# A change to a kernel

A Trainium2 kernel in raw Bass. Each change is traced through the code before it is run; then its result is given, and at the end why.

## The inputs

From the reference program:

~~~python
D_MODEL = 1024
BATCH = 1
SEQ = 1024
DEPTH = 1
PLE_DIM = 256
MLA_HEADS = 8
QK_NOPE = 64
QK_ROPE = 32
V_HEAD = 64
Q_LORA = 384
KV_LORA = 256
ROPE_THETA = 10000.0
Q_BLOCK = 128
SSM_WIDTH = 512
SSM_GROUP = 16
SSM_GROUPS = SSM_WIDTH // SSM_GROUP
SSM_STATE = 64
DT_MIN = 1e-3
DT_MAX = 1e-1
D_FF = 2816
LN_EPS = 1e-5
RMS_EPS = 1e-6
ALPHA = (2.0 * DEPTH) ** 0.25
BETA = (8.0 * DEPTH) ** -0.25
MLA_WIDTH = MLA_HEADS * V_HEAD
SPLIT_POINTS = (Q_LORA,
                Q_LORA + KV_LORA,
                Q_LORA + KV_LORA + QK_ROPE,
                Q_LORA + KV_LORA + QK_ROPE + SSM_WIDTH,
                Q_LORA + KV_LORA + QK_ROPE + SSM_WIDTH + D_MODEL)
IN_COLS = Q_LORA + KV_LORA + QK_ROPE + SSM_WIDTH + 2 * D_MODEL
_first_inputs = first_inputs
_narrow_inputs = first_inputs
CTX_LEN = 256
GRID_W = 64
N_MIXERS = 4
BRANCH_W = D_MODEL // 2
MIX_W = N_MIXERS * BRANCH_W
HEAD_DIM = 64
N_HEADS_A = BRANCH_W // HEAD_DIM
A_CONV = 4
RG_C = 8.0
B_CONV = 3
def setup_inputs(seed=0):
    out = dict(first_inputs(seed))
    for name, value in second_inputs(seed + 1).items():
        if name != "x":
            out[name + "_2"] = value
    return out
def setup_inputs(seed=0):
    import zlib
    import numpy as np
    out = dict(_drawn_inputs(seed))
    spreads = {}
    factors = {'ctx_2': 64.0,
     'c_ctx_2': 64.0,
     'mod_b_2': 8.0,
     'norm_g_2': 8.0,
     'a_wr_2': 64.0,
     'a_br_2': 64.0,
     'a_wi_2': 52.696,
     'a_bi_2': 64.0,
     'a_lam_2': 40.088,
     'b_conv_2': 3.737,
     'c_conv_2': 25.252,
     'c_ln_g_2': 200.0,
     'c_ln_b_2': 200.0,
     'c_pw_2': 7.765,
     'c_pw_b_2': 200.0,
     'd_w_2': 4.682,
     'd_b_2': 200.0,
     'd_scale_2': 31.169,
     'a_conv_2': 8.0}
    for name, (base, spread) in spreads.items():
        noise = np.random.default_rng([zlib.crc32(name.encode()), seed]).standard_normal(out[name].shape)
        drawn = base * np.exp(spread * noise) if base else spread * noise
        out[name] = __import__('jax').numpy.asarray(drawn.astype(out[name].dtype))
    for name, factor in factors.items():
        out[name] = (out[name] * factor).astype(out[name].dtype)
    return out
~~~

## The kernel

This version passes the check below. Parts that the changes do not touch are left out, as marked.

~~~python
import itertools
import numpy as np
import concourse.bass as bass
from concourse import mybir
from concourse.alu_op_type import AluOpType as ALU
F32 = mybir.dt.float32
F32R = mybir.dt.float32r
I32 = mybir.dt.int32
ACT = mybir.ActivationFunctionType
AX = mybir.AxisListType
ALPHA = 2.0 ** 0.25
LN_EPS = 1e-5
RMS_EPS = 1e-6
SCALE = (64 + 32) ** -0.5
MAGIC = 12582912.0
NRAW, NSPLIT, NHS, NTMP = 3, 5, 5, 5
KB = 1024
LNS = ("ln1", "ln2", "ln3", "ln4")
POOLW = (2, 4, 8, 16)
LATENTS = ((1, 0), (2, 0), (0, 0), (3, 0), (4, 0), (1, 1), (2, 1), (0, 1), (5, 0), (3, 1), (4, 1), (5, 1))
# ... lines 21 to 26 stand in the diff
        self.sem, self.step, self.n, self.at, self.strict = sem, step, 0, {}, False
    def inc(self, *event):
        self.n += self.step
        self.at[event] = self.n
        return self.sem, self.step
    def same(self, *event):
        self.at[event] = self.n
    def __call__(self, *event):
        return self.sem, self.at[event] if self.strict else self.at.get(event, 0)
class Queue:
    def __init__(self, engine):
        self.do, self.seen = engine, {}
    def wait_ge(self, *events):
        for sem, value in events:
            if value > self.seen.get(sem.name, 0):
                self.seen[sem.name] = value
                self.do.wait_ge(sem, value)
class Silent:
    def wait_ge(self, *a, **k):
        return self
    then_inc = matmul = transpose = activation = tensor_tensor = tensor_scalar = wait_ge
    scalar_tensor_tensor = tensor_copy = memset = tensor_tensor_scan = reciprocal = wait_ge
    tensor_reduce = dma_start = wait_ge
class Ring:
    def __init__(self, n):
        self.n, self.at, self.ends, self.slot, self.before = n, 0, {}, {}, {}
# ... lines 53 to 57 left out
    def take(self, use, *ends):
        i = self.at % self.n
        self.at += 1
        self.slot[use], self.before[use] = i, self.ends.get(i, ())
        self.ends[i] = ends
        return i
# ... lines 64 to 67 left out
class Units:
    def __init__(self, kinds):
        self.kinds, self.taken, self.halved, self.left = kinds, 0, 0, set()
        self.limit = len(kinds)
    def take(self):
        self.taken += 1
        return self.taken - 1
# ... lines 75 to 79 left out
    def next_half(self):
        while self.halved < self.limit:
            n = self.halved
            if n >= NRAW and self.kinds[n - NRAW] == "raw" and n - NRAW not in self.left:
                return None
            if self.kinds[n] == "split":
                if self.before(n) >= 0 and self.before(n) not in self.left:
# ... lines 87 to 93 left out
def group3(out, pairs, first=True, last=True):
    flat = [p for (lh, ll), (rh, rl) in pairs for p in ((lh, rh), (lh, rl), (ll, rh))]
    return [(out, l, r, first and i == 0, last and i == len(flat) - 1) for i, (l, r) in enumerate(flat)]
def group(out, pairs, first=True, last=True):
    return [(out, l, r, first and i == 0, last and i == len(pairs) - 1) for i, (l, r) in enumerate(pairs)]
def build(nc, t, plan):
# ... lines 100 to 106 left out
    ac = signal("activation_done", 1)
# ... lines 108 to 214 left out
    banks, tmps, misc = Ring(7), Ring(NTMP), Ring(2)
# ... lines 216 to 275 left out
    def tensor(e):
# ... lines 277 to 282 left out
        def mms(items):
            for out, l, r, first, last in items:
                done = d.matmul(out, l, r, start=first, stop=last)
# ... lines 286 to 290 left out
        def release(u):
            w.left.add(u)
            mm.same("unit", u)
        def product8(u, h, use, tag, pair=xs_pair, beside=False, within=False):
            if h == 1 and not beside:
                flush()
            e.wait_ge(w_hi(u), w_lo(u), *banks.free(use))
            for k in range(8):
                if within and k == 4:
                    hook()
                e.wait_ge(ac("xs", tag, k, h), ve("xs", tag, k, h))
                done = mms(group3(bank(*use), [(blk(u, 128 * k), pair(k, h))], first=k == 0, last=k == 7))
            done.then_inc(*mm.inc(*use))
            if (h == 0 or beside) and within is False:
                hook()
# ... lines 306 to 332 left out
        def merge_norm(h):
            mean, var = ("ln2", "mean", h), ("ln2", "var", h)
            banks.take(mean, (ve, "ln2", "mean", h))
            e.wait_ge(ve("ones"), ve("ln2", "sum", 7, h), *banks.free(mean))
            mms([(bank(*mean), ones[:], HELD[:, h, :], True, True)]).then_inc(*mm.inc(*mean))
            yield
            banks.take(var, (ac, "rs", "ln2", h))
            e.wait_ge(ve("ln2", "sqs", 7, h), *banks.free(var))
            mms([(bank(*var), ones[:], squares("ln2", 0, h), True, True)]).then_inc(*mm.inc("ln2", "var", 7, h))
            yield
        def mod_turn(m):
            use = ("mt", m)
            banks.take(use, (ve, "mt", m))
            e.wait_ge(ac("mod", m), dma("const")("cols"), *banks.free(use))
            trs([(bank(*use)[:, 4 * j:4 * j + 4], HELD[0:4, m % 2, 128 * j:128 * j + 128], ident[0:4, 0:4])
                 for j in range(4)]).then_inc(*mm.inc(*use))
        def mod_unit(n):
            m, q = divmod(n, 4)
            if q == 0 and m:
                mod_turn(m - 1)
                e.wait_ge(ac("mod", m - 1))
            u = w.take()
            e.wait_ge(w_hi(u), w_lo(u), ac("cvs"), ve("cvs"))
            mms([(PS[0:4, 7, :], CVS[:, 2 * q + k, :], blk(u, 512 * k, 512)[r], q + k + r == 0, q + k + r == 5)
                 for k in range(2) for r in range(2)]).then_inc(*mm.inc("mod", n))
            release(u)
# ... lines 359 to 377 stand in the diff
                at_ = [divmod(len(fs) * m + q, 8) for q in range(len(fs))]
                e.wait_ge(*banks.free(use))
                for j, _ in at_:
                    e.wait_ge(w_hi(us[j]), w_lo(us[j]))
                for f in fs:
                    e.wait_ge(ac(name, "hs", f, h), ve(name, "hs", f, h))
                mms(group3(bank(*use), [(blk(us[j], 128 * i), (HS[:, f % NHS, 0, half(h)], HS[:, f % NHS, 1, half(h)]))
                                        for f, (j, i) in zip(fs, at_)])).then_inc(*mm.inc(*use))
            def drop(g, us, m):
                n = len(GROUPS[g])
                for j, u in enumerate(us):
# ... lines 389 to 396 stand in the diff
                        mods += 1
                for g in range(4):
                    if fi == (4, 8, 12, 16)[g]:
                        us, n = [], len(GROUPS[g])
                        for m in range(8):
                            while 8 * len(us) < n * (m + 1):
                                us.append(w.take())
                            for h in range(2):
                                down_one(g, us, m, h)
                            drop(g, us, m)
            us = [w.take() for _ in GROUPS[4]]
            for m in range(8):
                down_one(4, us, m, 0)
                if m == 1 and with_mod:
                    mod_turn(5)
            side = norm(name, 0)
            for m in range(8):
                down_one(4, us, m, 1)
                hook()
                drop(4, us, m)
            flush()
            side = norm(name, 1)
        def latents():
            us = {i: w.take() for i in (1, 2, 0, 3, 4, 5)}
            for n, (i, h) in enumerate(LATENTS):
                use = ("lat", i, h)
# ... lines 423 to 426 left out
                for k in range(8):
# ... lines 428 to 430 left out
                    done = mms(group3(bank(*use), [(blk(us[i], 128 * k), xs_pair(k, h))], first=k == 0, last=k == 7))
# ... lines 432 to 440 left out
        def u_rows():
            us = [w.take() for _ in range(4)]
            for p in range(2):
# ... lines 444 to 446 left out
                for j, u in enumerate(us):
# ... lines 448 to 451 left out
                    for s in rows:
# ... lines 453 to 458 left out
                        mms(group3(bank("ub", s), pairs, first=j == 0, last=j == 3)).then_inc(*mm.inc("ub", j, s))
# ... lines 460 to 463 left out
        def taps(c):
# ... lines 465 to 468 left out
            for j2 in range(2):
# ... lines 470 to 474 left out
                for par, use in enumerate(uses):
                    rows, ps, items = slice(64 * par, 64 * par + 64), bank(*use)[0:16], []
                    for j in range(2):
                        gp, o = 4 * c + 2 * j2 + j, 256 * j
                        items += group(ps[:, o + 112:o + 240], pair(rows, 0, gp, 0, 8), last=False)
                        items += group(ps[:, o + 112:o + 128], pair(rows, 1, gp, 8, 9), first=False)
                        items += group(ps[:, o:o + 112], pair(rows, 1, gp, 1, 8))
# ... lines 482 to 490 left out
                 for j in range(4)]).then_inc(*mm.inc(*use))
        def bt_turn(c):
            for i in range(2):
                use = ("bt", c, i)
                banks.take(use, (ac, *use))
                e.wait_ge(ve("bt", c // 2), *banks.free(use))
                trs([(bank(*use)[:, 128 * j:128 * j + 128], BT[:, 4 * c + 2 * i + j // 2, j % 2].rearrange("p s c -> p (s c)"),
                      ident[:]) for j in range(4)]).then_inc(*mm.inc(*use))
        def states(c):
            for i in range(2):
                use = ("s", c, i)
                banks.take(use, (ac, *use))
                e.wait_ge(ac("ubt", 7), ac("bt", c, 1), *banks.free(use))
                for j in range(2):
                    gp = (4 * c + 2 * i + j) % 16
                    for r in range(2):
                        o = 128 * (2 * j + r)
                        for par in range(2):
                            done = mms([(bank(*use)[64 * par:64 * par + 64, o:o + 128],
                                         BW[c % 2][:, 2 * i + j, r, 64 * par:64 * par + 64], UB[:, 2 * gp + par, :], True, True)])
                done.then_inc(*mm.inc(*use))
        def state_inputs():
            for c in range(4):
                taps(c)
                for _ in range((4, 3, 3, 1)[c]):
                    yield
            for q in range(2):
# ... lines 518 to 530 stand in the diff
                    use = ("zk", g8, par)
                    banks.take(use, (ac, *use))
                    e.wait_ge(dma("km")("km"), ac("ubt", 7), *banks.free(use))
                    mms([(bank(*use)[:, 128 * j:128 * j + 128], UB[:, 8 * g8 + 2 * j + par, :], KM[:, 8 * g8 + 2 * j + par, :],
                          True, True) for j in range(4)]).then_inc(*mm.inc(*use))
                yield
        def state_outputs():
            for g8 in range(4):
                uses = [("zs", g8, par) for par in range(2)]
                for use in uses:
                    banks.take(use, (ve, *use))
                    e.wait_ge(ve("sr", 127, 0), ve("sr", 127, 1), dma(f"cz{g8}")("cz", 1), *banks.free(use))
                both = []
                for par, use in enumerate(uses):
                    rows, items = slice(64 * par, 64 * par + 64), []
                    for j in range(4):
                        gp, pairs = 4 * g8 + j, []
                        for r in range(2):
                            pairs.append((S[rows, gp, r, :], CZ[g8][0][rows, r, j, :]))
                            pairs.append((S[rows, 16 + gp, r, :], CZ[g8][1][rows, r, j, :]))
                        items += group(bank(*use)[:, 128 * j:128 * j + 128], pairs)
                    both.append(items)
                for item in zip(*both):
                    done = mms(item)
                done.then_inc(*mm.inc("zs", g8))
        def z_turn(m):
            for s4 in range(2):
# ... lines 558 to 566 left out
        def gate_products():
            parts = state_inputs()
            for i in range(16):
# ... lines 570 to 573 left out
                for h in range(2):
# ... lines 575 to 577 left out
                    for k in range(8):
                        if k == 4:
                            next(parts, None)
                        done = mms(group3(bank(*use), [(blk(u, 128 * k), xs_pair(k, h))], first=k == 0, last=k == 7))
# ... lines 582 to 593 left out
        def context_rows():
            for ct in range(4):
# ... lines 596 to 598 left out
                mms(group(bank(*use)[:, 0:256], [(raw(u, 128 * k, 128), CX[:, k, :]) for k in range(8)])).then_inc(*mm.inc(*use))
# ... lines 600 to 725 left out
        def merge():
            nonlocal side
            def out_product(u, m, h):
                use = ("wo", m, h)
                banks.take(use, (ve, *use))
                product8(u, h, use, "mh", pair=mh_pair, beside=h == 1, within=m in (3, 6) and h == 1 or None)
# ... lines 732 to 748 left out
        def embed():
            nonlocal side
            first = {name: w.take() for name in EMBED_UNITS}
            again = {name: w.take() for name in EMBED_UNITS[:5]}
            for n, (m, h) in enumerate(EMBED):
                us = first if n < 12 else again
# ... lines 755 to 760 left out
                product8(us[m], h, use, "ln3", beside=True, within=n in (1, 2, 8, 9, 10, 12) or None)
# ... lines 762 to 771 left out
        def plane(ct, *names):
            us = [w.take() for _ in names]
            for h in range(2):
                for u, (name, sig, end) in zip(us, names):
                    use = (name, ct, h)
                    banks.take(use, (sig, end, ct, h))
                    product8(u, h, use, "h")
# ... lines 779 to 787 left out
        def first_planes():
# ... lines 789 to 791 left out
            for h in range(2):
                if h:
                    banks.skip()
                for i, (u, (name, sig, end)) in enumerate(zip(us, names)):
# ... lines 796 to 798 left out
                    for k in range(8):
# ... lines 800 to 802 left out
                        done = mms(group3(bank(*use), [(blk(u, 128 * k), xs_pair(k, h))], first=k == 0, last=k == 7))
# ... lines 804 to 806 left out
                    elif i in (1, 3):
# ... lines 808 to 848 left out
        def outputs():
            nonlocal side
            def ab_pass(ms):
                for m in ms:
                    u = w.take()
                    for h in range(2):
                        use = ("ab", m, h)
                        banks.take(use, (ve, *use))
                        product8(u, h, use, "ab", beside=True)
# ... lines 858 to 892 left out
            for m in range(4, 8):
# ... lines 894 to 900 left out
                mms(group3(bank(*use), [(blk(us[m // 2], c + 128 * k), xs_pair(k, 1)) for k in range(4)], first=False)).then_inc(
# ... lines 902 to 930 left out
        banks.ends[7] = ((ac, "mod", 5),)
# ... lines 932 to 949 left out
    def scalar(e):
# ... lines 951 to 963 left out
        def halves():
            while (n := w.next_half()) is not None:
                e.wait_ge(loaded(n))
                if w.before(n) >= 0:
                    e.wait_ge(mm("unit", w.before(n)))
                act(WS[:, n % NSPLIT, 0, :], raw(n), ACT.Copy).then_inc(*w_hi.inc(n))
        def release(*us):
            w.left.update(us)
            halves()
# ... lines 973 to 1006 left out
        def ffn(name, with_mod):
            nonlocal side
            mods = 0
            def up(fis):
                us = {fi: (w.take(), w.take()) for fi in fis}
                for h in range(2):
                    for fi in fis:
                        beside_product(h)
                        beside_product(h)
                        use1, use2 = (name, "s1", fi, h), (name, "s2", fi, h)
                        tmps.take(use1, (ve, name, "mul", fi, h))
                        e.wait_ge(mm(name, "up1", fi, h), *tmps.free(use1))
                        act(tmp(*use1), bank(name, "up1", fi, h), ACT.Silu).then_inc(*ac.inc(name, "silu", fi, h))
                        tmps.take(use2, (ve, name, "hs", fi, h))
                        e.wait_ge(ve(name, "mul", fi, h), *hs_free(name, fi))
                        act(HS[:, fi % NHS, 0, half(h)], tmp(*use2), ACT.Copy).then_inc(*ac.inc(name, "hs", fi, h))
                        if h:
                            release(*us[fi])
            def mod_unit(n):
                m, q = divmod(n, 4)
                w.left.add(w.take())
# ... lines 1028 to 1032 left out
                halves()
            def drop(g, us, m):
                n = len(GROUPS[g])
                for j, u in enumerate(us):
                    if u not in w.left and 8 * (j + 1) <= n * (m + 1):
                        release(u)
            for fi in range(22):
                if fi != 1:
                    up([0, 1] if fi == 0 else [fi])
                if with_mod and fi:
# ... lines 1043 to 1054 left out
            for m in range(8):
                hook()
                drop(4, us, m)
                if m == 1 and not with_mod:
# ... lines 1059 to 1061 left out
            if not with_mod:
# ... lines 1063 to 1123 left out
                    e.wait_ge(mm("tp", c, j2), dma(f"kmd{c % 2}")("st", c - 2, 7) if c > 1 else dma("spill_x")("x"))
                    act(TP[c % 2][:, 4 * j2 + par:4 * j2 + par + 3:2, :],
                        bank("tp", c, j2, par)[0:16].rearrange("p (g k) -> p g k", g=2)[:, :, 0:240],
                        ACT.Copy).then_inc(*ac.inc("tp", c, j2, par))
        def u_turn(g4):
            e.wait_ge(mm("ubt", g4), mm("tp", 3, 1), dma("ca1")("st", 3, 1))
            act(UB[:, 4 * g4:4 * g4 + 4, :], bank("ubt", g4).rearrange("p (g k) -> p g k", k=128), ACT.Copy).then_inc(
                *ac.inc("ubt", g4))
        def bt_turn(c):
            for i in range(2):
                e.wait_ge(mm("bt", c, i), mm("s", c - 2, 1) if c > 1 else mm("ubt", 7))
                act(BW[c % 2][:, 2 * i:2 * i + 2], bank("bt", c, i).rearrange("p (g r k) -> p g r k", r=2, k=128),
                    ACT.Copy).then_inc(*ac.inc("bt", c, i))
        def states(c):
            d_ = c // 4
            for i in range(2):
                dg = 4 * c + 2 * i
                v = bank("s", c, i).rearrange("p (g r k) -> p g r k", r=2, k=128)
                e.wait_ge(mm("s", c, i), mm("bt", c, 1))
                act(S[:, dg:dg + 2, :, 1 - d_:128 - d_], v[:, :, :, d_:127 + d_], ACT.Copy).then_inc(*ac.inc("s", c, i))
        def state_inputs():
            for c in range(4):
                taps(c)
                for _ in range((4, 3, 3, 1)[c]):
                    yield
            for q in range(2):
# ... lines 1150 to 1162 stand in the diff
                    e.wait_ge(mm("zk", g8, 1))
                    act(z_part(g8, par), bank("zk", g8, par).rearrange("p (g s c) -> p g s c", s=8, c=16), ACT.Copy).then_inc(
                        *ac.inc("zk", g8, par))
                yield
        def state_outputs():
            for g8 in range(4):
                for par in range(2):
                    z = z_part(g8, par)
                    e.wait_ge(ve("zs", g8, par))
                    act(z, z, ACT.Gelu_apprx_tanh).then_inc(*ac.inc("gelu", g8, par))
        def z_turns():
            for m in range(4):
                e.wait_ge(mm("zt", m, 0), mm("zs", 3))
                act(ZT[:, m, :].rearrange("p (k s) -> p s k", s=8)[:, 0:4, :],
                    bank("zt", m, 0).rearrange("p (s k) -> p s k", k=128), ACT.Copy).then_inc(*ac.inc("zt", m, 0))
                e.wait_ge(ac("zt", m, 0), ve("zt", m, 1))
                act(ZTH[:, m, :], ZT[:, m, :], ACT.Copy).then_inc(*ac.inc("zts", m))
                if m == 2:
                    for k in range(8):
                        use = ("sq", "cx", k // 2)
                        if k % 2 == 0:
                            tmps.take(use, (mm, "sq", "cx", 0, k + 1))
                        e.wait_ge(dma("cx")("cx"), *tmps.free(use))
                        act(tmp(*use)[:, 256 * (k % 2):256 * (k % 2) + 256], CX[:, k, :], ACT.Square).then_inc(
                            *ac.inc("sq", "cx", 0, k))
                yield
# ... lines 1189 to 1261 left out
        def attention():
# ... lines 1263 to 1325 left out
            def exps(n):
# ... lines 1327 to 1330 left out
                elif n < 2:
# ... lines 1332 to 1412 left out
        def embed():
            nonlocal side
            first = {name: w.take() for name in EMBED_UNITS}
            again = {name: w.take() for name in EMBED_UNITS[:5]}
            halves()
# ... lines 1418 to 1422 left out
            def gate(n):
                m, h = EMBED[n]
                us, use = first if n < 12 else again, ("pg", m, h)
# ... lines 1426 to 1428 left out
                if h == 1 or m < 4:
                    w.left.add(us[m])
                if n in (3, 11, 15):
                    w.left.add(us["ab"[m // 4]])
                w.limit = w.taken + 4 if n == 15 else len(plan)
                halves()
# ... lines 1435 to 1442 left out
            w.left.update((first[3], first["a"]))
            w.limit = first["b"] + 1
            halves()
# ... lines 1446 to 1468 left out
        def gates(n, ct):
            for s in range(2):
                for q, (dst, name) in enumerate(((RG, "a_br"), (GG, "a_bi"))):
# ... lines 1472 to 1474 left out
                    elif ct:
# ... lines 1476 to 1496 left out
        def mixer():
            for ct in range(4):
# ... lines 1499 to 1538 left out
                else:
# ... lines 1540 to 1543 left out
                    halves()
# ... lines 1545 to 1665 left out
        for h in range(2):
            for k in range(8):
                if k % 4 == 0:
                    w.limit = 2 * h + k // 4 + 1
                    halves()
# ... lines 1671 to 1673 left out
        halves()
# ... lines 1675 to 1691 left out
    def vector(e):
# ... lines 1693 to 1696 left out
        def ts(out, a, s1, s2, op0, op1=None):
            if op1 is None:
# ... lines 1699 to 1714 left out
        def halves():
            while (n := w.next_half()) is not None:
                e.wait_ge(w_hi(n))
                tt(WS[:, n % NSPLIT, 1, :], raw(n), WS[:, n % NSPLIT, 0, :].bitcast(F32), ALU.subtract).then_inc(*w_lo.inc(n))
        def release(*us):
            w.left.update(us)
            halves()
# ... lines 1722 to 1726 left out
        def norm_add(name, i, h, src, ready, held, order=range(8)):
# ... lines 1728 to 1731 left out
            elif i > 1:
# ... lines 1733 to 1793 left out
        def ffn(name, with_mod, scale, held):
# ... lines 1795 to 1798 left out
            def up(fis):
                us = {fi: (w.take(), w.take()) for fi in fis}
                for h in range(2):
                    for fi in fis:
                        beside_product(h)
                        beside_product(h)
                        use1, use2 = (name, "s1", fi, h), (name, "s2", fi, h)
                        e.wait_ge(ac(name, "silu", fi, h), mm(name, "up3", fi, h), *tmps.free(use2))
                        tt(tmp(*use2), tmp(*use1), bank(name, "up3", fi, h), ALU.mult).then_inc(*ve.inc(name, "mul", fi, h))
                        e.wait_ge(ac(name, "hs", fi, h), ve(name, "mul", fi, h))
                        low(HS[:, fi % NHS, 1, half(h)], tmp(*use2), HS[:, fi % NHS, 0, half(h)]).then_inc(*ve.inc(name, "hs", fi, h))
                        if h:
                            release(*us[fi])
# ... lines 1812 to 1821 left out
            def drop(g, us, m):
                n = len(GROUPS[g])
                for j, u in enumerate(us):
                    if u not in w.left and 8 * (j + 1) <= n * (m + 1):
                        release(u)
            for fi in range(22):
                if fi != 1:
                    up([0, 1] if fi == 0 else [fi])
                if fi == 0:
                    scale()
                if with_mod and fi:
# ... lines 1833 to 1845 left out
            for m in range(8):
                down_one(4, m, 0)
                if m == 1 and with_mod:
# ... lines 1849 to 1958 left out
        def ssm_steps():
# ... lines 1960 to 1978 left out
            def exponential(z, ex, em1, n, r, q, width=32):
# ... lines 1980 to 2011 left out
                if em1 is not None:
# ... lines 2013 to 2193 left out
                e.wait_ge(ve("kr0", 0))
            tt(HELD[64:96, 0, :], rope[64:96, half(h)], CS0[64:96, half(h)], ALU.mult).then_inc(*ve.inc("kra", h))
            tt(HELD[64:96, 1, :], rope[96:128, half(h)], CS0[96:128, half(h)], ALU.mult).then_inc(*ve.inc("krb", h))
            e.wait_ge(ve("kra", h), ve("krb", h))
            tt(rope[64:96, half(h)], HELD[64:96, 0, :], HELD[64:96, 1, :], ALU.add).then_inc(*ve.inc("kr1", h))
            tt(rope[96:128, half(h)], HELD[64:96, 0, :], HELD[64:96, 1, :], ALU.add).then_inc(*ve.inc("kr0", h))
        def glu():
            rstd("cx", 0, HELD[:, 0, :], width=256)
            for k in range(8):
                e.wait_ge(ve("rs", "cx", 0), ve("gc", 1))
                stt(CX[:, k, :], CX[:, k, :], GC[:, 1, k:k + 1], HELD[:, 0, 0:256], ALU.mult, ALU.mult).then_inc(*ve.inc("cxy", k))
            for j in range(2):
                u = w.take()
                for m in (2 * j, 2 * j + 1):
                    for h in range(2):
                        x = tmp("glu", m, h)
                        e.wait_ge(ac("glu", m, h), ac("zt", m, 0), ve("zt", m, 1))
                        tt(x, x, ZT[:, m, half(h)], ALU.mult).then_inc(*ve.inc("glm", m, h))
                        e.wait_ge(ac("zg", m, h), ve("glm", m, h))
                        low(ZG[:, 1, m, half(h)], x, ZG[:, 0, m, half(h)]).then_inc(*ve.inc("zg", m, h))
                release(u)
                rope_k(j)
        def ssm_rows(j):
            u = w.take()
            for m in (2 * j, 2 * j + 1):
                for h in range(2):
# ... lines 2220 to 2226 stand in the diff
            d.memset(VK[:, :, 259:262], 0.0).then_inc(*ve.inc("vkp", 1))
            for ct in range(4):
                u = w.take()
                for n in range(2):
                    o, x = 3 * n, KX[n][:, ct]
                    e.wait_ge(ac("vk", ct), ve("vkp", 1), mm("glu", 3, 1))
                    ts(x, VK[:, ct, o:o + 256], col("a_conv", 16 * n + ct), None, ALU.mult).then_inc(*ve.inc("kx0", n, ct, 0))
                    for j in range(1, 4):
                        e.wait_ge(ve("kx0", n, ct, j - 1))
                        stt(x, VK[:, ct, o + j:o + j + 256], col("a_conv", 16 * n + 4 * j + ct), x, ALU.mult, ALU.add).then_inc(
                            *ve.inc("kx0", n, ct, j))
                    ve.same("kx", n, ct)
                release(u)
            ssm_rows(0)
            for n in range(2):
                e.wait_ge(ac("cgt", 3, n, 1), mm("cgt", 3, n, 1))
                tt(KG[n][:], KG[n][:], KX[n][:], ALU.mult).then_inc(*ve.inc("kg", n))
            ssm_rows(1)
            for n in range(2):
                e.wait_ge(ac("kexp", n, 3), ac("ktanh", n, 3))
                stt(KR[n][:], KX[n][:], 1.0, KR[n][:], ALU.add, ALU.mult).then_inc(*ve.inc("kv1", n))
                e.wait_ge(ve("kv1", n))
                ts(KX[n][:], KR[n][:], -1.0, 1.0, ALU.mult, ALU.add).then_inc(*ve.inc("kv2", n))
                e.wait_ge(ve("kv2", n))
                stt(KR[n][:], KR[n][:], 2.0, KR[n][:], ALU.subtract, ALU.mult).then_inc(*ve.inc("kv3", n))
            def split(name, dst, i0, n):
# ... lines 2253 to 2271 left out
        def attention():
# ... lines 2273 to 2305 left out
                tt(x, x, ps[64:128, 0:256], ALU.add).then_inc(*ve.inc("ot0", j))
                e.wait_ge(ve("ot0", j))
                tt(x, x, ps[0:64, 256:512], ALU.mult).then_inc(*ve.inc("ot", j))
            def row_max(n):
                mx, nb, _, _ = stat(n)
                e.wait_ge(mm("sc", n))
                d.tensor_reduce(mx, PS[:, 2 + 2 * (n % 2):4 + 2 * (n % 2), :], AX.XY, ALU.max).then_inc(*ve.inc("mx", n))
                e.wait_ge(ve("mx", n))
                ts(nb, mx, -SCALE, None, ALU.mult).then_inc(*ve.inc("nb", n))
            def normal(n):
                _, _, sm, ri = stat(n)
                e.wait_ge(ac("ex", n))
                d.reciprocal(ri, sm).then_inc(*ve.inc("ri", n))
                e.wait_ge(ve("ri", n), dma("const")("cols"))
                if n > 3:
                    e.wait_ge(mm("val", n // 2 - 2))
                ts(weight(n), ident[:], ri, None, ALU.mult).then_inc(*ve.inc("wt", n))
            def turn_out(n):
                p, o = (n // 2) % 2, 128 * (n % 2)
                for g in range(2):
                    e.wait_ge(ac("pt", n, g))
                    low(PT[:, p, 1, 4 * g:4 * g + 4, o:o + 128], PS[:, 6 + g, :].rearrange("p (k q) -> p k q", q=128),
                        PT[:, p, 0, 4 * g:4 * g + 4, o:o + 128]).then_inc(*ve.inc("pt", n, g))
            def o_split(m, hs=(0, 1)):
                for h in hs:
                    e.wait_ge(ac("ots", m, h))
# ... lines 2332 to 2337 stand in the diff
                    low(KH[64:128, q, 1, half(h)], LR[0][64:128, half(h)], KH[64:128, q, 0, half(h)]).then_inc(*ve.inc("kr", h, q))
            ve.same("kr")
            for i in (0, 1):
                v_out(0, i)
            for h in range(2):
                q_out(0, h)
            for i in (2, 3):
                v_out(0, i)
            for n in range(67):
                if 1 <= n < 65:
                    row_max(n - 1)
                if n >= 5 and n % 2 == 1:
                    o_out((n - 5) // 2)
                if 2 <= n < 66:
                    normal(n - 2)
                    turn_out(n - 2)
                if n in (59, 61, 63):
                    o_split((n - 59) // 2)
                hd, i = (n - 1) // 8, (n - 1) % 8
                if n and hd < 7:
                    if i in (1, 2):
                        q_out(hd + 1, i - 1)
                    if i in (3, 4):
                        k_out(hd + 1, i - 3)
                if n in (35, 36):
                    for q in range(2):
# ... lines 2364 to 2425 left out
        def embed():
            nonlocal side
            first = {name: w.take() for name in EMBED_UNITS}
# ... lines 2429 to 2431 left out
            def add(n):
                m, h = EMBED[n]
                us, s, x = first if n < 12 else again, tmp("pg", m, h), X[:, m, half(h)]
                e.wait_ge(ac("pg", m, h), mm("pp", m, h))
                tt(s, s, bank("pp", m, h), ALU.mult).then_inc(*ve.inc("pp", m, h))
                e.wait_ge(ve("pp", m, h), ac("sx", m, h))
                tt(x, x, s, ALU.add).then_inc(*ve.inc("pe", m, h))
                norm_add("ln4", n % 8, h, X, x_now, ve("ln3", "y", 7, h), [k for k, g in EMBED if g == h])
                if h == 1 or m < 4:
                    w.left.add(us[m])
                if n in (3, 11, 15):
                    w.left.add(us["ab"[m // 4]])
                w.limit = w.taken + 2 if n == 15 else len(plan)
                halves()
            halves()
# ... lines 2447 to 2453 left out
            w.left.update((first[3], first["a"]))
            w.limit = first["b"] + 1
            halves()
# ... lines 2457 to 2548 left out
        def mixer():
            for ct in range(4):
                us = [w.take() for _ in range(5)]
                if ct == 0:
# ... lines 2553 to 2556 left out
                    halves()
# ... lines 2558 to 2686 left out
        def outputs():
# ... lines 2688 to 2743 left out
            for m in range(8):
# ... lines 2745 to 2749 left out
                elif m > 2:
                    add_square(m - 1, 0, m - 1, ve("sqs", m - 2, 0), HELD[:, 0, :])
            add_square(7, 0, 7, ve("sqs", 6, 0), HELD[:, 0, :])
            for m in range(4, 8):
# ... lines 2754 to 2758 left out
                elif m == 6:
                    add_first(1, 4)
                elif m == 7:
# ... lines 2762 to 2787 left out
        for h in range(2):
            for k in range(8):
                if k % 4 == 0:
                    w.limit = 2 * h + k // 4 + 1
                    halves()
# ... lines 2793 to 2795 left out
        halves()
# ... lines 2797 to 2821 left out
    def sync(e):
        d = e.do
        at_unit = 0
        def loads(to):
            nonlocal at_unit
            for n in range(at_unit, to):
                if n >= NRAW:
                    e.wait_ge(mm("unit", n - NRAW) if plan[n - NRAW] == "raw" else w_lo(n - NRAW))
                d.dma_start(raw(n), t["W"][n]).then_inc(*dma(f"unit{n % NRAW}").inc(n))
            at_unit = to
# ... lines 2832 to 2870 left out
        loads(2)
        for q in range(1, 4):
            x_load(0, q)
        loads(3)
# ... lines 2875 to 2878 left out
        loads(98)
# ... lines 2880 to 2885 left out
        d.dma_start(DX[:, :, half(0)], X[:, :, half(0)]).then_inc(*dma("spill_x").inc("first"))
        loads(100)
        e.wait_ge(ac("x1", 7, 1))
        d.dma_start(DX[:, :, half(1)], X[:, :, half(1)]).then_inc(*dma("spill_x").inc("x"))
        loads(101)
        e.wait_ge(ve("lat", "kv", 1, 1), ac("lat", 0, 0), ac("lat", 0, 1))
        d.dma_start(DL[:, 0:3, :], LAT[:, 0:3, :]).then_inc(*dma("lat").inc("kv"))
        loads(103)
        e.wait_ge(ve("lat", "q", 2, 1))
        d.dma_start(DL[:, 3:6, :], LAT[:, 3:6, :]).then_inc(*dma("lat").inc("q"))
        loads(104)
        store_powers(0)
        store_powers(1)
        loads(108)
# ... lines 2900 to 2909 left out
        loads(109)
        for i in range(2, 16):
            for h in range(2):
                store_gate(i, h)
            loads(min(108 + i, 121))
# ... lines 2915 to 2918 left out
                load_powers(2)
            if i == 12:
                e.wait_ge(mm("zk", 3, 1))
                load_powers(0)
                load_powers(1)
            if i == 14:
                e.wait_ge(mm("zs", 0))
                load_powers(3)
                e.wait_ge(mm("zs", 2))
                d.dma_start(CX[:], t["ctxT"].rearrange("k p n -> p k n")).then_inc(*dma("cx").inc("cx"))
        e.wait_ge(dma("lat")("q"), mm("zt", 3, 1), mm("gb", 7, 1))
        load_latent(0)
        d.dma_start(CS0[64:128, :], t["rope"]).then_inc(*dma("cs0").inc("cs"))
        d.dma_start(GWC[:], t["gw"].rearrange("c p (a n) -> p c a n", a=5)[:, :, 0:4]).then_inc(*dma("gwc").inc("gwc"))
        for i in (1, 2, 3):
            load_latent(i)
        e.wait_ge(mm("glu", 3, 1))
        load_gate(0)
        load_gate(1)
        e.wait_ge(ve("glm", 3, 1))
        for i in (4, 5):
            load_latent(i)
        loads(129)
        for m in range(8):
            for h in range(2):
                e.wait_ge(ve("yb", m, h))
# ... lines 2945 to 2951 stand in the diff
        for m in range(2):
            e.wait_ge(ve("ot", 8 * m + 7))
            d.dma_start(DO[:, m, :], OT[:, m, :]).then_inc(*dma(f"spill_o{m}").inc("o"))
            loads(136 + 2 * m)
        e.wait_ge(mm("hk", 3, 1), mm("hv", 1, 3), mm("hq", 7, 1), dma("spill_o0")("o"), dma("spill_o1")("o"))
        d.dma_start(OTB[:], DO).then_inc(*dma("ob").inc("ob"))
        for m in (0, 1):
            load_weighted(m)
        loads(139)
        e.wait_ge(mm("sc", 63))
        for m in range(8):
            e.wait_ge(stored("ga", m, 0), stored("ga", m, 1))
            d.dma_start(GA[:, m, :], DGA[m]).then_inc(*dma(f"ga{m}").inc("ga"))
            if m == 1:
                e.wait_ge(mm("val", 31))
            if m == 3:
                e.wait_ge(ac("ots", 3, 1), ve("ots", 3, 1))
            if m in (1, 2, 3, 4, 5, 6):
                load_weighted(m + 1)
        loads(143)
        e.wait_ge(mm("ya", 7, 1), dma("spill_x")("x"))
        for q in range(4):
            d.dma_start(XA[:, 2 * q:2 * q + 2, :], DX[:, 2 * q:2 * q + 2, :]).then_inc(*dma(f"mx{q}").inc("x"))
        loads(215)
        e.wait_ge(mm("ln3", "dn", 4, 7, 0))
        for h in range(2):
            for k in range(2):
                d.dma_start(HSf[:, 2 * k + h, 1, 0:512], t["pT"][k, :, half(h)]).then_inc(*dma("pe").inc("pe"))
        loads(232)
        d.dma_start(CNT[:], t["cnt"].rearrange("p (a n) -> p a n", a=4)).then_inc(*dma("cnt").inc("cnt"))
        for ct in range(4):
# ... lines 2983 to 2989 left out
            for row, name, n in ((4 + ct, "zbm", 7), (ct, "zam", 8), (12 + ct, "zdm", 9)):
                loads(235 + 10 * ct + n)
                for h in range(2):
                    store_cat(row, h, ve(name, ct, h))
            loads(245 + 10 * ct)
        e.wait_ge(*[cat_in(row, h) for row in range(6) for h in range(2)], ve("bh", 3, 1), mm("dw", 3, 1), ve("pl", 3))
        d.dma_start(RW[:], DC[0:6].rearrange("k p n -> p k n")).then_inc(*dma("rw").inc("rw"))
        loads(278)
# ... lines 2998 to 3004 left out
        loads(280)
        for m in range(4):
            for h in range(2):
                store_cat(8 + m, h, ve("cp", m, h))
            if m % 2:
                loads(281 + m // 2)
        loads(285)
# ... lines 3012 to 3016 left out
        loads(289)
        e.wait_ge(*[cat_in(8 + k, h) for k in range(4) for h in range(2)], mm("ab", 4, 1))
        d.dma_start(XSf[:, 1, 0:4, :], DC[8:12].rearrange("k p n -> p k n")).then_inc(*dma("rows2").inc("rows"))
        loads(293)
# ... lines 3021 to 3034 left out
        banks.n = 7
# ... lines 3036 to 3070 left out
    for fi in range(22):
# ... lines 3072 to 3075 left out
        if fi in (4, 8, 12):
# ... lines 3077 to 3083 left out
def pack(i):
# ... lines 3085 to 3120 left out
    first = [pg[0], pg[1], pp[0], pg[2], pg[3]]
    w += [(u, "split") for u in first + [pg[4], pg[5], pp[1], pg[6], pg[7]] + first]
# ... lines 3123 to 3169 left out
    def states(f, b):
        v = np.stack([f, b])
        v = v.reshape((2, 16, 2) + v.shape[2:])
        v = np.moveaxis(v, (2, 3), (0, 1))
        return v.reshape((128, 32) + v.shape[4:])
    lam = [states(i[f"ssm_{n}_f"][0], i[f"ssm_{n}_b"][0]) for n in ("lam_re", "lam_im")]
    lam.append(states(*(np.repeat(i[f"ssm_log_dt_{d}"][0][:, None], 64, axis=1) for d in "fb")))
    sb = np.stack([states(i[f"ssm_b_{r}_f"][0], i[f"ssm_b_{r}_b"][0]) for r in ("re", "im")], axis=1)
    sc = np.stack([states(*(i[f"ssm_c_{r}_{d}"][0].transpose(0, 2, 1) for d in "fb")) for r in ("re", "im")], axis=1)
# ... lines 3179 to 3206 left out
~~~

## The check

Each version is built for the chip and then run in the instruction-level simulator with its race detector on. The run must end, and the outputs must be finite and agree with the reference within bounds. A version can fail by a data race, a semaphore race, a deadlock, NaN or inf, wrong values, a read of memory that it has not written, or a refusal by the build. The simulator fills memory that was never written with NaN and refuses most reads of bytes that still belong to an earlier tile.

## Change 1, to the kernel above

~~~diff
--- before.py
+++ after.py
@@ -21,6 +21,8 @@
 EMBED = [(m, 0) for m in range(8)] + [(m, 1) for m in (4, 5, 6, 7, 0, 1, 2, 3)]
 EMBED_UNITS = (0, 1, "a", 2, 3, 4, 5, "b", 6, 7)
 MERGE = [(m, 0) for m in range(8)] + [(m, 1) for m in (3, 4, 5, 6, 7, 0, 1, 2)]
+STATES = (((1, 0), (1, 1)), ((0, 0), (1, 2), (0, 1)), ((1, 3), (0, 2), (1, 4)), ((0, 3), (1, 5), (0, 4)),
+          ((1, 6), (0, 5), (1, 7)), ((0, 6), (0, 7)))
 GROUPS = (range(0, 4), range(4, 8), range(8, 12), range(12, 17), range(17, 22))
 class Signal:
     def __init__(self, sem, step):
@@ -359,19 +361,28 @@
         def ffn(name, tag, with_mod):
             nonlocal side
             mods = 0
-            def up(fis):
-                us = {fi: (w.take(), w.take()) for fi in fis}
+            def up(fis, ahead=None, done=None):
+                us = {fi: (w.take() if done is None else done, w.take()) for fi in fis}
+                one_more = None
                 for h in range(2):
                     first = h == 0 and len(fis) == 2
                     for fi in fis:
                         use1, use3 = (name, "up1", fi, h), (name, "up3", fi, h)
-                        banks.take(use1, (ac, name, "silu", fi, h))
+                        early = done is not None and h == 0
+                        if not early:
+                            banks.take(use1, (ac, name, "silu", fi, h))
                         banks.take(use3, (ve, name, "mul", fi, h))
-                        product8(us[fi][0], h, use1, tag, within=first)
+                        if not early:
+                            product8(us[fi][0], h, use1, tag, within=first)
                         product8(us[fi][1], h, use3, tag, within=None if first else False)
                         if h:
                             release(us[fi][0])
                             release(us[fi][1])
+                    if ahead and h == 0:
+                        one_more, use1 = w.take(), (name, "up1", ahead, 0)
+                        banks.take(use1, (ac, name, "silu", ahead, 0))
+                        product8(one_more, 0, use1, tag, within=None)
+                return one_more
             def down_one(g, us, m, h):
                 fs, use = GROUPS[g], (name, "dn", g, m, h)
                 banks.take(use, (ve, *use))
@@ -389,8 +400,10 @@
                     if u not in w.left and 8 * (j + 1) <= n * (m + 1):
                         release(u)
             for fi in range(22):
-                if fi != 1:
-                    up([0, 1] if fi == 0 else [fi])
+                if fi == 0:
+                    more = up([0, 1], ahead=None if with_mod else 2)
+                elif fi > 1:
+                    up([fi], done=more if fi == 2 else None)
                 if with_mod and fi:
                     for _ in range(2 if fi < 4 else 1):
                         mod_unit(mods)
@@ -518,13 +531,14 @@
                 for g4 in range(4 * q, 4 * q + 4):
                     u_turn(g4)
                 yield
-            for c in range(9):
-                if c < 8:
-                    bt_turn(c)
-                if c:
-                    states(c - 1)
+            for group in STATES:
+                for turn_, c in group:
+                    if turn_:
+                        bt_turn(c)
+                    else:
+                        states(c)
                 yield
-            for _ in range(24):
+            for _ in range(27):
                 yield
             for g8 in range(4):
                 for par in range(2):
@@ -1150,13 +1164,14 @@
                 for g4 in range(4 * q, 4 * q + 4):
                     u_turn(g4)
                 yield
-            for c in range(9):
-                if c < 8:
-                    bt_turn(c)
-                if c:
-                    states(c - 1)
+            for group in STATES:
+                for turn_, c in group:
+                    if turn_:
+                        bt_turn(c)
+                    else:
+                        states(c)
                 yield
-            for _ in range(24):
+            for _ in range(27):
                 yield
             for g8 in range(4):
                 for par in range(2):
@@ -2220,7 +2235,9 @@
                     use = ("yb", m, h)
                     e.wait_ge(mm(*use), dma(f"gbr{m % 2}")(m), *tmps.free(use))
                     tt(tmp(*use), bank(*use), GBR[:, m % 2, half(h)], ALU.mult).then_inc(*ve.inc(*use))
-            release(u)
+            w.left.add(u)
+            if j < 3:
+                halves()
         def context():
             e.wait_ge(mm("gb", 7, 1))
             d.memset(VK[:, :, 0:3], 0.0).then_inc(*ve.inc("vkp", 0))
@@ -2332,6 +2349,7 @@
                     low(OTS[:, 1, m, half(h)], heads_out(m)[:, half(h)], OTS[:, 0, m, half(h)]).then_inc(*ve.inc("ots", m, h))
             for h in range(2):
                 k_out(0, h)
+            halves()
             for h in range(2):
                 for q in range(2):
                     e.wait_ge(ac("kr", h, q))
@@ -2945,7 +2963,7 @@
                 store_rows(DGY, ("yb", m, h))
             if m < 6:
                 load_gate(m + 2)
-            loads((130, 131, 131, 132, 132, 133, 133, 134)[m])
+            loads((130, 131, 131, 132, 132, 133, 133, 133)[m])
         e.wait_ge(mm("yb", 7, 1))
         d.dma_start(CS[64:128, :], t["rope"]).then_inc(*dma("cs").inc("cs"))
         loads(135)
~~~

### Trace

1. The diff, in order.
 - Constant `STATES` is new: tuples of (turn flag, c).
 - Tensor `up` gains `ahead` and `done`. It takes a fifth unit, and the bank for ("up1", 2, 0), between the h = 0 and h = 1 products of fi 0 and 1.
 - Tensor `ffn` loop: `ahead=None if with_mod else 2`, then `done=more` for fi 2.
 - Tensor and scalar `state_inputs`: the nine-step loop becomes six groups, and 24 idle yields become 27. BW, S and the ring banks are touched.
 - Vector `ssm_rows`: `release(u)` becomes `w.left.add(u)`, with `halves()` only for j < 3.
 - Vector `attention`: `halves()` is added after the two `k_out(0, h)`.
 - Sync: the last entry of the load list goes from 134 to 133.

2. Unit numbering in `up`. The old tensor order is fi 0: a, a+1; fi 1: a+2, a+3; fi 2: a+4, a+5. In the new one, `one_more` is a+4 inside the first call. The second call then evaluates `(w.take() if done is None else done, w.take())`, giving (a+4, a+5). Scalar and vector still take two units per fi, so fi 2 is (a+4, a+5) there too. With mod, `more` is None and nothing changes. The numbering agrees.

3. Are five split units live at once too many? `NSPLIT` is 5, and a to a+4 occupy five different slots of `WS`. The split of a+4 needs the slot's predecessor, a−1, to be in `w.left`. That is a unit of the phase before the feed-forward, not one of a..a+3. So the h = 1 releases of fi 0 and 1 are not needed for it by the slot rule. Its raw load waits `w_lo(a+1)`, which comes earlier. Could a `w.limit` set in `merge` hold a+4 back until those releases? The scalar and vector `merge` lines are left out. No printed line sets such a limit there; the printed limits belong to embed and start-up. This stays open as a risk only.

4. Hooks. `product8(one_more, 0, use1, tag, within=None)` runs no hook, since `within and k == 4` is false and `within is False` is false. At fi 2, h = 0 one hook is lost. But `product8` with h = 1 calls `flush()` at fi 0, so the pending side work is issued before fi 2 is reached. The early product needs only `xs` at h = 0, which the preceding products already awaited.

5. Banks in `up`, on a ring of 8, leaving side work out. h = 0 takes 0, 1, 2, 3; the early product takes 4; h = 1 takes 5, 6, 7, 0; up3 of fi 2 takes 1; fi 2 at h = 1 takes 2 and 3. Bank 4 is reused only after `silu 2 0`, registered as its end. Scalar reaches that silu after fi 0 and 1 at h = 1; those need banks 5, 6, 7, 0, freed by h = 0 silus and muls. No cycle appears. Extra side takes shift the slots, yet each take still waits its predecessor's end. `mm("up1", 2, 0)` merely gets a smaller count on the in-order tensor queue; the Trainium skill states that matmuls complete in program order.

6. `STATES`, sequence. Old: bt0; bt1 s0; bt2 s1; bt3 s2; bt4 s3; bt5 s4; bt6 s5; bt7 s6; s7. New, flattened: bt0 bt1 s0 bt2 s1 bt3 s2 bt4 s3 bt5 s4 bt6 s5 bt7 s6 s7. The two are identical, so only the yields move. 9 + 24 = 33 = 6 + 27, and the zk part starts at the same step. Tensor and scalar have the same edit.

7. Does a group make tensor wait for a scalar copy of the same group? Tensor `states(c)` waits `ac("bt", c, 1)`.
 - Group 2 (s0, bt2, s1) needs bt0 and bt1, both from group 1.
 - Group 3 (bt3, s2, bt4) needs bt2 from group 2.
 - Group 4 needs bt3 and bt4 from group 3; group 5 needs bt5; group 6 needs bt6 and bt7.
 
 Every need reaches one step back, as the old loop's did. Scalar's `bt_turn` waits `mm("s", c-2, 1)`; bt2 needs s0, earlier on the tensor queue, so BW[0] is rewritten only after its readers.

8. Banks in a group. The parts run at k == 4 of a gate product, whose bank is open, and again after the product. Groups 2 to 5 take 6 banks: 1 + 6 = 7, one less than the ring of 8. No take of the group lands on the open bank, so there is no self-wait and no overwrite of a half-built sum. The group's banks wait for the previous group's scalar copies, the same one-step distance as in step 7.

9. `ve("bt", c // 2)`. bt6 moves from state step 6 to step 4. Could vector produce BT only after a later gate product? Vector's interleaving is left out, so no printed line forms that cycle.

10. Vector `ssm_rows` and loads. The load list lets j = 0, 1, 2 consume loads to 131, 132, 133, i.e. units 130, 131, 132. Originally j = 3 met unit 133, loaded at m = 7. That makes the ssm units 125 to 128, five below. Now unit 133 is loaded by `loads(135)`, after `mm("yb", 7, 1)` and the issue of the CS load. Its raw slot waits `w_lo(130)`, already issued at j = 0; unit 134 waits `w_lo(131)`, issued at j = 1. Neither needs the deferred `w_lo(133)`.

11. Does the later load block scalar? Its split of 133 already waits `mm("unit", 128)`, which is the end of the yb 7 1 product. Sync waits the same product and `ve("yb", 7, 1)`, which vector issues before the deferred `halves()`. All of these come earlier, so no ring forms.

12. Does `k_out(0, h)` need unit 133, whose low half is now split only afterwards? By width, 256 rows of key and value weights fill two 128 by 1024 units and 384 rows of query weights fill three. Five units from 129 then end at 133. The printed order is `k_out`, `v_out`, `q_out`, and `halves()` stands ahead of value and query work. If the key weights lie first, hk(0) does not need 133. The tensor lines that would settle this are left out.

13. Weighing. Slots, counts, banks and step totals agree on the printed lines. The riskiest access is the early read of unit a+4 in `WS`; `e.wait_ge(w_hi(u), w_lo(u), *banks.free(use))` guards it, and the five-slot ring gives it a place. What remains is a hang through hidden limits or the deferred split. The forecast is that the version passes.

Verdict before the run: it passes the check (chance of passing: 82 in 100).

### Result

The version passed the check. It also gave the right result on a Trainium2 chip.

## Why change 1 passed

A near version deadlocked:

~~~text
DeadlockException: Deadlock detected!
simulate(): machine quiescent with 11 timeline(s) still parked — deadlock:
  Core 0: DVE waits for SP, SP waits for DVE.
  Core 0: DVE is stuck at I-23789 (TensorTensor, kernel.py:1711): dma_cs (Sem138) is 0 and must be >= 16. SP I-654 (DMACopy, kernel.py:2967) would add 16, but comes 1 instruction after I-652, where SP is stuck.
  Core 0: SP is stuck at I-652 (DMACopy, kernel.py:2847): weight_lo_done (Sem105) is 126 and must be >= 127. DVE I-23960 (TensorTensor, kernel.py:1711) would add 1, but comes 92 instructions after I-23789, where DVE is stuck; 162 more instructions would add to it.
[cut]
~~~

From that version to this one:

~~~diff
--- before.py
+++ after.py
@@ -2350,4 +2350,5 @@
             for h in range(2):
                 k_out(0, h)
+            halves()
             for h in range(2):
                 for q in range(2):
@@ -2963,5 +2964,5 @@
             if m < 6:
                 load_gate(m + 2)
-            loads((130, 131, 131, 132, 132, 133, 133, 134)[m])
+            loads((130, 131, 131, 132, 132, 133, 133, 133)[m])
         e.wait_ge(mm("yb", 7, 1))
         d.dma_start(CS[64:128, :], t["rope"]).then_inc(*dma("cs").inc("cs"))
~~~

The fragile place is the split that `ssm_rows(3)` no longer issues, because `halves()` there now runs only for `j < 3`. `loads(134)` would bring in unit 133, whose raw slot waits `w_lo(130)`.

In the near version that load stood just before the CS load. SP stopped at I-652 with `weight_lo_done` 126, needing 127. DVE stopped at I-23789 waiting for `dma_cs`, which I-654, the next SP instruction named, would raise. The 127th low half, I-23960, came 92 instructions later on DVE. DVE's stuck instruction is likely rope work in the query products; the helper's line does not name it.

Two edits separate the versions. With `133` as the last entry, SP issues the CS load before unit 133 is requested by `loads(135)`, so the CS load no longer depends on `w_lo(130)`. The new `halves()` after `k_out(0, h)` also issues the owed split earlier, before the value and query work. Either edit alone: not run.

The rule comes from the code and the message: a queue stops at its first unmet wait, so nothing that the engine which must satisfy that wait needs first may stand behind it. In the old kernel the `release(u)` at j = 3 issued that split before attention, so 134 was safe.

The trace in hindsight. The forecast was right, but the decisive risk was closed with a wrong count. Step 10 says "ssm units 125 to 128"; the message and the old load list give 122 to 125, so releasing 125 at j = 3 admits 130. Its "`w_lo(130)`, already issued at j = 0" is false: `weight_lo_done` was still 126 after `ve("yb", 7, 1)`. "`w_lo(131)`, issued at j = 1" is false: unit 131's split slot follows unit 126, outside those four. "the deferred `w_lo(133)`" is `w_lo(130)`, so "Neither needs" is false for unit 133. The releases at j = 0, 1, 2 admit the splits of 127, 128 and 129, which let units 130, 131 and 132 load; step 10 took the loaded units for the split ones.

Step 11's "`mm("unit", 128)`, which is the end of the yb 7 1 product" should name 125, and the split that waits for it is 130's. Step 12's "from 129" carries the same wrong count: the unit after the ssm units is 126, five units from there would end at 130, and the deferred low half to ask about is 130's, not 133's; which unit holds the key weights is left out. Step 13's "Slots, counts, banks and step totals agree" therefore does not hold for step 10's slots. Step 5's "freed by h = 0 silus and muls" holds for bank 0 only; in its own count 5, 6 and 7 were last used before the feed-forward. Steps 3 and 9 also left hidden lines open; the pass settles both in the simulator.

To carry over. When a weight split is deferred past a release, find which load waits for that split from the slot arithmetic, and check that no DMA needed by the splitting engine first is queued behind that load.
